# A change to a kernel

A Trainium2 kernel in raw Bass. Each change is traced through the code before it is run; then its result is given, and at the end why.

## The inputs

From the reference program:

~~~python
D_MODEL = 1024
BATCH = 1
SEQ = 256
DEPTH = 2
GRID_W = 64
CTX_LEN = 256
N_MIXERS = 4
Q_BLOCK = 128
ROPE_THETA = 10000.0
NORM_EPS = 1e-6
CONV_WIDTH = 31
CONV_PAD = CONV_WIDTH // 2
GQA_HEADS = 16
GQA_KV_HEADS = 4
GQA_GROUP = GQA_HEADS // GQA_KV_HEADS
GQA_HEAD_DIM = D_MODEL // GQA_HEADS
POOL_WINDOWS = (2, 4, 8, 16)
POOL_GROUP = D_MODEL // len(POOL_WINDOWS)
MLA_HEADS = 16
MLA_NOPE = 64
MLA_ROPE = 32
MLA_V = 64
MLA_QK = MLA_NOPE + MLA_ROPE
MLA_Q_LORA = 768
MLA_KV_LORA = 256
D_FF = 4 * D_MODEL
N_CONV = (DEPTH + 3) // N_MIXERS
N_GQA = (DEPTH + 2) // N_MIXERS
N_POOL = (DEPTH + 1) // N_MIXERS
N_MLA = DEPTH // N_MIXERS
MEM_LEN = 256
EPS = 1e-6
N_NORMS = 8
D_FF_2 = 2816
RW_HEADS = 8
RW_HEAD_DIM = 64
RW_WIDTH = RW_HEADS * RW_HEAD_DIM
RW_DECAY_RANK = 64
RW_AAA_RANK = 64
RW_GATE_RANK = 128
RW_LN_EPS = 64e-5
RW_SIZES = (RW_WIDTH, RW_WIDTH, RW_WIDTH, RW_DECAY_RANK, RW_AAA_RANK, RW_GATE_RANK)
RT_HEADS = 4
RT_KEY_DIM = 128
RT_VAL_DIM = 128
def setup_inputs(seed=0):
    out = dict(first_inputs(seed))
    for name, value in second_inputs(seed + 1).items():
        if name != "x":
            out[name + "_2"] = value
    return out
def setup_inputs(seed=0):
    import zlib
    import numpy as np
    out = dict(_drawn_inputs(seed))
    spreads = {}
    factors = {'conv_b_dw': 3.282,
     'conv_ln_b': 5.32,
     'gqa_q_norm': 8.0,
     'gqa_k_norm': 8.0,
     'rw_ln_g_2': 4.845,
     'rw_ln_b_2': 4.373,
     'rt_gn_g_2': 3.887,
     'rt_gn_b_2': 3.958,
     'dsa_q_norm_g_2': 6.167,
     'dsa_kv_norm_g_2': 8.0,
     'sc_conv_b_2': 48.675}
    for name, (base, spread) in spreads.items():
        noise = np.random.default_rng([zlib.crc32(name.encode()), seed]).standard_normal(out[name].shape)
        drawn = base * np.exp(spread * noise) if base else spread * noise
        out[name] = __import__('jax').numpy.asarray(drawn.astype(out[name].dtype))
    for name, factor in factors.items():
        out[name] = (out[name] * factor).astype(out[name].dtype)
    return out
~~~

## The kernel

This version passes the check below. Parts that the changes do not touch are left out, as marked.

~~~python
from contextlib import ExitStack, contextmanager
import numpy as np
import concourse.bass as bass
from concourse import mybir
F32 = mybir.dt.float32
F32R = mybir.dt.float32r
ACT = mybir.ActivationFunctionType
ALU = mybir.AluOpType
AX = mybir.AxisListType.X
P = 128
T = 256
D = 1024
KT = D // P
RING = 4
HALVES = 3
TURN = 12
FF1_TILES = 4096 // P
FF2_TILES = 2816 // P
M0_PANELS = 30
M1_PANELS = 17
# ... lines 21 to 30 stand in the diff
TOPK = 64
NEG = -1.0e30
TAKEN = -3.0e38
EPS = 1e-6
VECTORS = (
    [("c", 16), ("b_mod", 96), ("norm1", 16), ("norm2", 16), ("dw", TAPS * KT), ("dw_b", KT), ("ln_g", KT),
# ... lines 37 to 45 stand in the diff
        at[name] = (n, width)
        n += width
# ... lines 48 to 53 stand in the diff
    c = {"ident": np.eye(P, dtype=f), "ones": np.ones((P, P), f)}
    c["blk"] = (p[:, None] // 64 == p[None, :] // 64).astype(f)
    def rotation(half):
        m = np.zeros((P, P), f)
        for i in range(P):
            first = i % (2 * half) < half
# ... lines 60 to 90 left out
    c["causal"] = np.concatenate([np.where(s[None, :P] <= p[:, None], 0.0, NEG),
                                  np.where(s[None, :] <= P + p[:, None], 0.0, NEG)], 1)
    c["eps"] = np.tile(np.array([EPS, 64e-5, 0.0, 1.0]), (P, 1))
    return np.ascontiguousarray(np.concatenate([c[n].astype(f) for n, _ in CONSTS], 1))
# ... lines 95 to 120 stand in the diff
    add(k_panels(qkv[:, 1280:1536]), k_panels(qkv[:, :1024]))
    add(k_panels(a["gqa_w_o"][0]))
    mlp(1)
    def ffn(layer, which):
        gate, up = (k_panels(a[n][layer, which]) for n in ("ffn_w_gate_2", "ffn_w_up_2"))
        down = row_panels(a["ffn_w_down_2"][layer, which])
# ... lines 127 to 166 left out
    return np.ascontiguousarray(np.concatenate([v[n] for n, _ in VECTORS], 1))
# ... lines 168 to 171 left out
        self.key, self.eng, self.plan, self.n = key, eng, plan, 0
    def step(self, ins, name=None):
        self.n += 1
        if name is not None:
            self.plan[self.key, name] = self.n
    def base(self, name):
        self.plan[self.key, name] = self.n
    @contextmanager
    def loop(self, turns):
        start = self.n
        with self.eng.Fori(0, turns) as i:
            yield i
        self.n = start + (self.n - start) * turns
def build(nc, const, vec, xs, mem, weights, out, plan):
    with ExitStack() as ctx:
        def sb(name, *shape, dt=F32):
            return ctx.enter_context(nc.sbuf_tensor(name, [P, *shape], dt))
        def sem(name):
            return ctx.enter_context(nc.semaphore(name))
# ... lines 191 to 194 left out
        con = sb("con", CON_N)
        vecs = sb("vecs", VEC_N)
        X = sb("X", KT, 2 * T)
        H = sb("H", KT, 2 * T)
# ... lines 199 to 209 stand in the diff
        full = [sem(f"panel_full{s}") for s in range(RING)]
        natives_done = sem("natives_done")
        lowers_ready = sem("lowers_ready")
        uppers_ready = sem("uppers_ready")
        splits_used = sem("splits_used")
        pe_done, act_done, dve_done, pool_done = (sem(f"{k}_done") for k in ("pe", "act", "dve", "pool"))
        sems = {"pe": pe_done, "act": act_done, "dve": dve_done, "pool": pool_done, "native": natives_done,
                "split": splits_used}
        def at(key, name):
# ... lines 219 to 225 stand in the diff
            return con[:, start:start + width]
        def v(name, i=0, n=1):
            start, _ = VEC_AT[name]
            return vecs[:, start + i:start + i + n]
        def area(at, *shape):
# ... lines 231 to 233 left out
            if len(shape) == 2:
                ap = ap.rearrange("p (a b) -> p a b", a=shape[0])
            if len(shape) == 3:
# ... lines 237 to 250 stand in the diff
        LAT = slice(T, 2 * T)
        ACC = lambda k: ps[:, 4 + k // 2, (k % 2) * T:(k % 2 + 1) * T]
# ... lines 253 to 259 stand in the diff
        GV = area(4096, 4, 2 * P)
        GO = area(5120, KT, T)
# ... lines 262 to 266 left out
        SBI = area(12800, 2, T)
# ... lines 268 to 293 left out
        SU, GB = area(3104, 4, 260), area(4160, 4, T)
        DQ, QI, QL, CKT = area(5184, 4, T), area(6208, 4, T), area(7232, 8, T), area(9280, 2, P)
        RL, SCO, WK, BI, OL = area(9536, 2, T), area(13568, 2, T), area(14080, 2, T), area(14592, 2, T), area(15104, 8, T)
        TOP = small[:, 32:48].rearrange("p (t e) -> p t e", t=2)
        SHH = area(17152, 4, T)
# ... lines 299 to 303 left out
        XA_UNITS = [(h, t, 2) for h in range(4) for t in range(2)]
        DSA_UNITS = [(h, t, t + 1) for h in range(8) for t in range(2)]
# ... lines 306 to 311 stand in the diff
                    native, split = freed(n - RING)
                    if native:
                        sp.wait_ge(natives_done, native)
                    if split:
                        sp.wait_ge(lowers_ready, split)
                sp.dma_start(ring[:, n % RING, :], weights[n]).then_inc(full[n % RING], 16)
            for b in range(4):
                sp.wait_ge(pool_done if b else dve_done, at("pool" if b else "dve", f"f3_x{b}"))
                sp.dma_start(out[:, 2 * b:2 * b + 2, :], X[:, 2 * b:2 * b + 2, LAT]).then_inc(out_stored, 16)
            sp.wait_ge(out_stored, 64)
        @block.tensor
        def _(pe):
            s = Steps("pe", pe, plan)
# ... lines 325 to 331 stand in the diff
                pe.wait_ge(full[slot], value if i is None else 16 * (TURN // RING) * i + value)
                return ring[:, slot, :]
            def used(ins, name=None):
                ins.then_inc(natives_done, 1)
                if name is not None:
                    plan["native", name] = natives[0]
            def turns(n, count):
                panels[0] += (n - 1) * TURN
                count[0] += (n - 1) * TURN
# ... lines 341 to 346 left out
            def column_sums(bank, src, tiles, name, what=ones, wait=None):
                for k in range(tiles):
                    if wait:
                        pe.wait_ge(sems[wait[0]], at(wait[0], wait[1] + f"{k}"))
                    ins = pe.matmul(bank, what, src(k), start=(k == 0), stop=(k == tiles - 1))
                s.step(ins.then_inc(pe_done, 1), name)
# ... lines 353 to 384 left out
            def split_section(tag, size):
                plan["panel", tag], plan["split", tag] = panels[0], splits[0]
                sections.append((panels[0], size))
            def split_tile(dst, name, first=True, halves=lambda half, k: HS2[:, half, k, :]):
                w = split_panel()
                for k in range(KT):
                    ins = three_products(dst, w, slice(k * P, (k + 1) * P), halves(0, k), halves(1, k),
                                         first and k == 0, k == KT - 1)
                ins.then_inc(splits_used, 1)
                plan["split", name] = splits[0]
            def hidden_loop(tag, tiles, kinds):
# ... lines 396 to 434 left out
                for t in range(2 + n * body, tiles):
                    up(t)
                    plan["split", tag + ".last_up"] = splits[0]
# ... lines 438 to 473 stand in the diff
                else:
                    pe.wait_ge(act_done, at("act", "n0rms"))
# ... lines 476 to 507 stand in the diff
                    if u >= 2:
# ... lines 509 to 511 left out
                    s.step(pe.matmul(ps[:, 2 + u % 2, :], blk, SQ[:, u % 2, :], start=True, stop=True).then_inc(pe_done, 1), f"kq_sum{u}")
# ... lines 513 to 966 left out
            plan["panel", "total"] = panels[0]
            plan["split", "sections"] = tuple(sections)
# ... lines 969 to 976 stand in the diff
                for k in range(tiles):
                    if before:
                        before(k)
                    if wait:
                        act.wait_ge(sems[wait[0]], at(wait[0], wait[1].format(k)))
                    s.step(act.activation(dst(k), src(k), ACT.Square).then_inc(act_done, 1), f"{tag}sq{k}")
            def rms(tag, width, n, eps=eps6):
                act.wait_ge(pe_done, at("pe", tag + "sum"))
                s.step(act.activation(RS[:, 0, 0:width], ps[:, 2, 0:width], ACT.Sqrt, bias=eps, scale=1.0 / n).then_inc(act_done, 1),
                       tag + "rms")
            def mod_norm(tag, layer, which, segs, wait, last, shift=True, square=True, before=None):
# ... lines 988 to 993 left out
                for k in range(KT if shift else 0):
                    for g in segs:
                        act.wait_ge(dve_done, at("dve", f"{tag}g{k}_{g}"))
                        m = layer * 48 + 24 * which + k
                        ins = act.activation(H[:, k, g * T:(g + 1) * T], H[:, k, g * T:(g + 1) * T], ACT.Identity,
# ... lines 999 to 1005 stand in the diff
                    used = split - HALVES + 1
                    act.wait_ge(splits_used, used if i is None else used + i * TURN)
                act.copy(WS[:, split % HALVES, 0, :], ring[:, panel % RING, :]).then_inc(uppers_ready, 1)
            def uppers(tag, first, last):
                for n in range(first, last):
                    upper(tag, n)
            def first_uppers(tag):
                for n in range(HALVES):
                    upper(tag, n)
# ... lines 1015 to 1024 left out
            def hidden_act(tag, tiles, kinds, func, nxt=None):
# ... lines 1026 to 1052 left out
                        step_(2 + b, i)
                for t in range(2 + n * body, tiles):
# ... lines 1055 to 1091 stand in the diff
            first_uppers("pw2")
            for k in range(KT):
                act.wait_ge(dve_done, at("dve", f"ln_n{k}"))
                s.step(act.activation(H[:, k, :], CV[:, k, :], ACT.Silu, bias=v("ln_b", k), scale=v("ln_g", k)).then_inc(act_done, 1),
# ... lines 1096 to 1110 stand in the diff
                    act.wait_ge(dve_done, at("dve", f"kq_norm{u - 2}"))
                s.step(act.activation(KQR[:, u % 2, :], ps[:, 2 + u % 2, :], ACT.Sqrt, bias=eps6, scale=1.0 / 64).then_inc(act_done, 1),
# ... lines 1113 to 1338 left out
        def _(dve):
            s = Steps("dve", dve, plan)
            mod = lambda layer, which, k, g: MOD[:, layer * 48 + which * 8 + k, g:g + 1]
            def gain_shift(n, layer, gain, which):
                sc = MOD[:, layer * 48 + which * 8:layer * 48 + which * 8 + 8, :]
                s.step(dve.scalar_tensor_tensor(out=GS[:, n, :, :], in0=sc, scalar=1.0,
                                                in1=gain.unsqueeze(2).to_broadcast([P, KT, 2]),
                                                op0=ALU.add, op1=ALU.mult).then_inc(dve_done, 1))
            def invert(tag, width):
                dve.wait_ge(act_done, at("act", tag + "rms"))
                s.step(dve.reciprocal(RS[:, 0, 0:width], RS[:, 0, 0:width]).then_inc(dve_done, 1), tag + "inv")
                dve.wait_ge(dve_done, s.n)
            def mod_norm(tag, n, segs):
                t0 = min(segs) * T
                invert(tag, len(segs) * T)
                for k in range(KT):
                    for g in segs:
                        s.step(dve.scalar_tensor_tensor(
                            out=H[:, k, g * T:(g + 1) * T], in0=X[:, k, g * T:(g + 1) * T],
# ... lines 1358 to 1364 stand in the diff
            def first_lowers(tag):
                for n in range(HALVES):
                    lower(tag, n)
            def lowers(tag, first, last):
                for n in range(first, last):
                    lower(tag, n)
# ... lines 1371 to 1429 left out
            def gated_add(src, gate, k, g, name):
                s.step(dve.scalar_tensor_tensor(out=X[:, k, g * T:(g + 1) * T], in0=src, scalar=gate,
                                                in1=X[:, k, g * T:(g + 1) * T], op0=ALU.mult, op1=ALU.add).then_inc(dve_done, 1), name)
# ... lines 1433 to 1453 stand in the diff
                dve.wait_ge(act_done, at("act", f"sig{j}"))
# ... lines 1455 to 1479 stand in the diff
            for k in range(KT):
                s.step(dve.tensor_tensor(CV[:, k, :], CV[:, k, :], RS[:, 0, :], ALU.mult).then_inc(dve_done, 1), f"ln_n{k}")
            for k in range(KT):
# ... lines 1483 to 1518 stand in the diff
                    s.step(dve.reciprocal(KQR[:, u % 2, :], KQR[:, u % 2, :]).then_inc(dve_done, 1))
                    dve.wait_ge(dve_done, s.n)
# ... lines 1521 to 1532 left out
            def attention(tag, units, scale, out_src, out_dst, bias=None):
                for u in range(len(units) + 3):
                    if u < len(units):
                        L = units[u][2] * P
# ... lines 1537 to 1885 left out
            for t in range(2):
                L = (t + 1) * P
# ... lines 1888 to 1907 left out
            ffn("f3")
# ... lines 1909 to 1916 stand in the diff
                    cos = c("gqa_cos")[:, half * T:(half + 1) * T] if u < 4 else c("gqa_cos")[:, T:2 * T]
                    q = KQ[:, u, half * T:(half + 1) * T]
                    s.step(pool.tensor_tensor(q, q, cos, ALU.mult).then_inc(pool_done, 1))
# ... lines 1920 to 1970 left out
    plan = {}
    for _ in range(2):
        nc = bacc.Bacc("TRN2", target_bir_lowering=False, num_devices=1)
        ins = [nc.dram_tensor(n, arrays[n].shape, F32, kind="ExternalInput").ap() for n in arrays]
# ... lines 1975 to 1981 left out
    nc, _ = make(bacc, arrays)
    y = run(nc, [arrays], core_ids=[0]).results[0]["y"]
    return np.ascontiguousarray(y.transpose(2, 1, 0)).reshape(1, T, D)
~~~

## The check

Each version is built for the chip and then run in the instruction-level simulator with its race detector on. The run must end, and the outputs must be finite and agree with the reference within bounds. A version can fail by a data race, a semaphore race, a deadlock, NaN or inf, wrong values, a read of memory that it has not written, or a refusal by the build. The simulator fills memory that was never written with NaN and refuses most reads of bytes that still belong to an earlier tile.

## Change 1, to the kernel above

~~~diff
--- before.py
+++ after.py
@@ -21,10 +21,11 @@
 TAPS = 31
 PAD = TAPS // 2
 CHUNK = 512
-CHUNK_TILES = CHUNK // P
-CHUNK_PANELS = KT // 2
-FIRST_CHUNKS = 4
-MOD_CHUNKS = 24
+MOD_GROUPS = 6
+GROUP_PANELS = 2 * KT
+EARLY_TAPS = 10
+CONV_TILES = 8
+DIAGS = 8
 SEG = T + 2 * PAD
 RW_C = 64
 RW_LEVELS = 6
@@ -37,9 +38,10 @@
      ("ln_b", KT), ("gqa_q", 1), ("gqa_k", 1), ("norm_g", 128), ("mem_g", KT), ("rw_mu", 14), ("w0", 4), ("a0", 4),
      ("k_k", 4), ("k_a", 4), ("r_k", 4), ("rw_g", 4), ("rw_b", 4), ("rt_g", 4), ("rt_b", 4), ("dsa_q", 2),
      ("dsa_kv", 1), ("sc_w", 12), ("sc_b", 4)])
-CONSTS = [("ident", 128), ("ones", 128), ("blk", 128), ("gqa_rot", 128), ("rt_rot", 128), ("gqa_cos", 512),
+CONSTS = [("ident", 128), ("ones", 128), ("eps", 4), ("blk", 128), ("gqa_rot", 128), ("rt_rot", 128), ("gqa_cos", 512),
           ("gqa_sin", 512), ("rt_cos", 256), ("rt_sin", 256), ("rt_decay", 1024), ("rw_mask", 512),
-          ("rw_level", 128 * RW_LEVELS), ("causal", 384), ("eps", 4)]
+          ("rw_level", 128 * RW_LEVELS), ("causal", 384)]
+CON_HEAD = 260
 def columns(table):
     at, n = {}, 0
     for name, width in table:
@@ -48,6 +50,19 @@
     return at, n
 VEC_AT, VEC_N = columns(VECTORS)
 CON_AT, CON_N = columns(CONSTS)
+def first_stream():
+    mods, splits = "m" * GROUP_PANELS, "s" * (2 * KT)
+    order = mods + splits[:4]
+    for n in range(GROUP_PANELS):
+        order += "mm" + ("s" if n < 2 * KT - 4 else "")
+    return order + 3 * mods + "s" * KT
+FIRST = first_stream()
+NATIVE_AT = [n for n, kind in enumerate(FIRST) if kind == "m"]
+SPLIT_AT = [n for n, kind in enumerate(FIRST) if kind == "s"]
+MLP0 = []
+for quarter in range(4):
+    MLP0 += [("up", t) for t in range(8 * quarter + (quarter > 0), min(8 * quarter + 9, 32))]
+    MLP0 += [("down", 8 * quarter + j) for j in range(8)]
 def constant_arrays():
     f = np.float32
     p = np.arange(P)
@@ -95,26 +110,27 @@
 def k_panels(w):
     n = w.shape[1] // P
     return w.reshape(KT, P, n, P).transpose(2, 1, 0, 3).reshape(n, P, D)
-def column_panels(w):
-    n = w.shape[1] // CHUNK
-    return w.reshape(KT // 2, 2, P, n, CHUNK).transpose(3, 0, 2, 1, 4).reshape(-1, P, D)
+def group_panels(w):
+    n = w.shape[1] // (4 * CHUNK)
+    return w.reshape(KT, P, n, 2, D).transpose(2, 0, 3, 1, 4).reshape(-1, P, D)
 def row_panels(w):
     return w.reshape(-1, P, D)
 def weight_stream(a):
     out = []
     def add(*panels):
         out.extend(np.asarray(x).reshape(-1, P, D) for x in panels)
-    mod = np.concatenate([column_panels(a["w_mod"][0]), column_panels(a["w_mod"][1])])
-    add(mod[:FIRST_CHUNKS * CHUNK_PANELS])
+    mod = iter(np.concatenate([group_panels(a["w_mod"][0]), group_panels(a["w_mod"][1])]))
     pw1 = k_panels(a["conv_w_pw1"][0])
-    add(np.stack([pw1[:KT], pw1[KT:]], 1))
-    add(mod[FIRST_CHUNKS * CHUNK_PANELS:])
-    add(k_panels(a["conv_w_pw2"][0]))
+    split = iter(np.concatenate([np.stack([pw1[:KT], pw1[KT:]], 1).reshape(-1, P, D), k_panels(a["conv_w_pw2"][0])]))
+    for kind in FIRST:
+        add(next(mod if kind == "m" else split))
+    w_up, w_down = k_panels(a["w_ff1"][0]), a["w_ff2"][0].reshape(4, D, D)
+    w_down = np.concatenate([k_panels(w_down[q]) for q in range(4)])
+    for kind, n in MLP0:
+        add((w_up if kind == "up" else w_down)[n])
     def mlp(layer):
         up, down = k_panels(a["w_ff1"][layer]), row_panels(a["w_ff2"][layer])
         add(up[0:1], np.stack([up[1:], down[:-1]], 1), down[-1:])
-    mlp(0)
-    mlp(0)
     qkv = a["gqa_w_qkv"][0]
     keys = qkv[:, 1024:1280].reshape(D, 4, 1, 64)
     add(k_panels(np.concatenate([keys, keys], 2).reshape(D, 512)))
@@ -199,11 +215,10 @@
         RS = sb("RS", 2, 2 * T)
         MOD = sb("MOD", 96, 2)
         GS = sb("GS", 4, KT, 2)
-        SC = sb("SC", 16)
         small = sb("small", 64)
         ROOTS = small[:, 48:52]
         with ExitStack() as convolution:
-            convolution.enter_context(nc.sbuf_tensor("below", [P, 11264], F32))
+            HID = convolution.enter_context(nc.sbuf_tensor("HID", [P, 11, 2, 2 * T], F32R))
             CH = convolution.enter_context(nc.sbuf_tensor("CH", [P, 2, KT, 2 * T], F32R))
         arena = sb("arena", 22528)
         ps = ctx.enter_context(nc.psum_tensor("ps", [P, 8, 512], F32))
@@ -219,7 +234,7 @@
             return plan.get((key, name), 1)
         def after(key, name):
             return sems[key], at(key, name)
-        inputs_in = [sem(f"{n}_in") for n in ("con", "vec", "x", "mem")]
+        inputs_in = [sem(f"{n}_in") for n in ("con", "vec", "x", "mem", "con_rest")]
         out_stored = sem("out_stored")
         def c(name):
             start, width = CON_AT[name]
@@ -237,14 +252,15 @@
                 ap = ap.rearrange("p (a b c) -> p a b c", a=shape[0], b=shape[1])
             return ap
         def freed(n):
-            split = sum(min(max(n + 1 - start, 0), size) for start, size in plan.get(("split", "sections"), ()))
+            split = FIRST[:n + 1].count("s")
+            split += sum(min(max(n + 1 - start, 0), size) for start, size in plan.get(("split", "sections"), ()))
             return n + 1 - split, split
         def looped(tiles, per):
             return (tiles - 3) // (TURN // per)
         def after_up(t, kinds):
             return kinds - 1 if t == 0 else (kinds + 1) * t + kinds - 2
         TILE_STEPS = {1: (3, 1), 2: (5, 2)}
-        ACC_FREE = {"mlp0c": ("dve", "mlp0c.acc_free"), "mlp0l": ("dve", "mlp0l.acc_free"), "mlp1": ("dve", "mlp1.acc_free"),
+        ACC_FREE = {"mlp1": ("dve", "mlp1.acc_free"),
                     "f0": ("dve", "mlp1_x7"), "f1": ("act", "x0_scaled"), "f2": ("act", "f1_scaled"), "f3": ("act", "x1_scaled")}
         ident, ones, blk = c("ident"), c("ones"), c("blk")
         eps6, eps_rw = c("eps")[:, 0:1], c("eps")[:, 1:2]
@@ -253,7 +269,11 @@
         U = area(0, KT, 2, SEG)
         CV = area(4608, KT, 2 * T)
         SG = area(8704, 2, 2 * T)
-        ROWS = area(9728, 3, CHUNK)
+        ROWS = area(9728, 2, CHUNK)
+        SCP, DIAG = area(19456, KT, 32), area(19712, DIAGS, P)
+        RELU, RELU2 = area(19456, 2, 2 * T), area(20480, 2, 2 * T)
+        MOD_BANK = (6, 5, 6, 0, 6, 0)
+        TILE_BANK = (0, 1, 3, 4)
         HS, HT = area(0, 2, T), area(512, 2, T)
         SGT, SUT = area(1024, 2, T), area(1536, 2, T)
         KQ = area(0, 8, 2 * T)
@@ -306,6 +326,8 @@
         block = ctx.enter_context(nc.Block())
         @block.sync
         def _(sp):
+            sp.dma_start(vecs[:, :], vec).then_inc(inputs_in[1], 16)
+            sp.dma_start(con[:, 0:CON_HEAD], const[:, 0:CON_HEAD]).then_inc(inputs_in[0], 16)
             total = plan.get(("panel", "total"), RING)
             for n in range(total):
                 if n >= RING:
@@ -325,7 +347,7 @@
             panels, natives = [0], [0]
             sections = []
             def panel(i=None, back=0):
-                n = panels[0]
+                n = NATIVE_AT[natives[0]] if natives[0] < len(NATIVE_AT) else panels[0]
                 panels[0] += 1
                 natives[0] += 1
                 slot, value = n % RING, 16 * (n // RING + 1)
@@ -438,36 +460,50 @@
                     down(t - 1)
                 down(tiles - 1)
                 plan["split", tag + ".last"] = splits[0]
-            for q in range(2):
-                pe.wait_ge(inputs_in[q], 16)
-            def mod_rows(n, i=None):
-                for q in range(CHUNK_PANELS):
-                    w = panel(i)
-                    for k in range(2):
-                        c0 = 2 * (2 * q + k)
-                        ins = pe.matmul(ps[0:2, 4 + n % 3, :], SC[:, c0:c0 + 2], w[:, k * CHUNK:(k + 1) * CHUNK],
-                                        start=(q + k == 0), stop=(q == CHUNK_PANELS - 1 and k == 1))
-                    used(ins, f"mod_rows{n}")
-            def mod_turned(n, i=None):
-                copied = at("act", f"mod_row{n}")
-                pe.wait_ge(act_done, copied if i is None else copied + 3 * i)
-                for m in range(CHUNK_TILES):
-                    col = 2 * (CHUNK_TILES * n + m)
-                    dst = ps[:, 7, col:col + 2] if i is None else ps[:, 7, bass.ds(2 * CHUNK_TILES * 3 * i + col, 2)]
-                    ins = pe.matmul(dst, ROWS[0:2, n % 3, m * P:(m + 1) * P], ident[0:2, 0:2], start=True, stop=True)
-                s.step(ins.then_inc(pe_done, 1), f"mod_turned{n}")
+            def mod_panel(g, q):
+                k, right = q // 2, q % 2
+                w = panel()
+                if g and q == 0 and MOD_BANK[g] in MOD_BANK[:g]:
+                    pe.wait_ge(act_done, at("act", f"mod_row{g - 2}"))
+                if (g, q) == (3, 0):
+                    pe.wait_ge(dve_done, at("dve", f"glu{KT - 2}"))
+                for x in range(2):
+                    rows = slice(32 * (2 * right + x), 32 * (2 * right + x) + 32)
+                    ins = pe.matmul(ps[rows, MOD_BANK[g], :], SCP[:, k, :], w[:, x * CHUNK:(x + 1) * CHUNK], start=(k == 0),
+                                    stop=(k == KT - 1), skip_group_check=True)
+                used(ins, f"mod{g}")
+            def mod_turned(g):
+                pe.wait_ge(act_done, at("act", f"mod_row{g}"))
+                pick = ident.rearrange("p (c x) -> p c x", c=4)[:, :, 0:2]
+                for m in range(4):
+                    dst = ps[:, 7, 32 * g + 8 * m:32 * g + 8 * m + 8].rearrange("p (c x) -> p c x", c=4)
+                    ins = pe.matmul(dst, ROWS[:, g % 2, m * P:(m + 1) * P], pick, start=True, stop=True)
+                s.step(ins.then_inc(pe_done, 1), f"mod_turned{g}")
             def norm_sums(tag, t0, width):
                 column_sums(ps[:, 2, 0:width], lambda k: H[:, k, t0:t0 + width], KT, tag + "sum",
                             wait=("act", tag + "sq"))
+            def norm_sum(tag, k, key="act"):
+                pe.wait_ge(sems[key], at(key, f"{tag}sq{k}"))
+                ins = pe.matmul(ps[:, 2, :], ones, H[:, k, :], start=(k == 0), stop=(k == KT - 1), skip_group_check=True)
+                if k == KT - 1:
+                    s.step(ins.then_inc(pe_done, 1), tag + "sum")
+            pe.wait_ge(inputs_in[0], 16)
             pe.wait_ge(act_done, at("act", "silu_c"))
-            mod_rows(0)
-            for n in range(1, FIRST_CHUNKS):
-                mod_rows(n)
-                mod_turned(n - 1)
-            mod_turned(FIRST_CHUNKS - 1)
-            norm_sums("n0", 0, 2 * T)
+            for q in range(12):
+                mod_panel(0, q)
+            for b in range(4):
+                pe.wait_ge(dve_done, at("dve", f"n0_add{b}"))
+                ins = pe.matmul(ps[:, 2, :], ones, H[:, 2 * b, :], start=(b == 0), stop=(b == 3))
+            s.step(ins.then_inc(pe_done, 1), "n0sum")
+            for q in range(12, GROUP_PANELS):
+                mod_panel(0, q)
+            mod_turned(0)
             conv_halves = lambda half, k: CH[:, half, k, :]
-            split_section("pw1", 2 * KT)
+            rest = [(g, q) for g in range(1, MOD_GROUPS) for q in range(GROUP_PANELS)]
+            def mod_panels(first, last):
+                for g, q in rest[first:last]:
+                    mod_panel(g, q)
+            plan["panel", "pw1"], plan["split", "pw1"] = panels[0], splits[0]
             for j in range(KT):
                 if j >= 2:
                     pe.wait_ge(dve_done, at("dve", f"glu{j - 2}"))
@@ -476,32 +512,65 @@
                 if j == 0:
                     first_two((ps[:, 0, :], ps[:, 1, :]), (True, True), "pw1", conv_halves)
                     plan["split", "pw1_0_1"] = splits[0]
+                    mod_panels(0, 4)
                     continue
                 for q in range(2):
                     split_tile(ps[:, 2 * (j % 2) + q, :], f"pw1_{j}_{q}", True, conv_halves)
-            mod_turns = (MOD_CHUNKS - FIRST_CHUNKS) // 3
-            with s.loop(mod_turns) as i:
-                for n in range(FIRST_CHUNKS, FIRST_CHUNKS + 3):
-                    mod_rows(n, i)
-                    if n > FIRST_CHUNKS:
-                        mod_turned(n - 1, i)
-                mod_turned(FIRST_CHUNKS + 2, i)
-            turns(mod_turns, natives)
-            for n in range(FIRST_CHUNKS + 3 * mod_turns, MOD_CHUNKS):
-                mod_rows(n)
-                mod_turned(n)
-            column_sums(ps[:, 0, :], lambda k: CV[:, k, :], KT, "ln_mean", wait=("dve", "conv"))
+                    if (j, q) == (5, 0):
+                        mod_turned(1)
+                    mod_panels(4 * j + 2 * q, 4 * j + 2 * q + 2)
+            taps = [(tap, j) for tap in range(TAPS) for j in range(CONV_TILES, KT)]
+            def diagonal_tap(n):
+                tap, j = taps[n]
+                pe.wait_ge(act_done, at("act", f"diag{n}"))
+                if tap == 0:
+                    pe.wait_ge(dve_done, at("dve", f"glu{j}"))
+                ins = pe.matmul(ps[:, 4 + j - CONV_TILES, :].rearrange("p (g t) -> p g t", g=2), DIAG[:, n % DIAGS, :],
+                                U[:, j, :, tap:tap + T], start=(tap == 0), stop=(tap == TAPS - 1), skip_group_check=True)
+                s.step(ins.then_inc(pe_done, 1), f"tap{n}")
+            for n in range(3 * GROUP_PANELS):
+                mod_panels(32 + n, 33 + n)
+                for i in range(len(taps) * n // 48, len(taps) * (n + 1) // 48):
+                    diagonal_tap(i)
+                if n % GROUP_PANELS == 3:
+                    mod_turned(2 + n // GROUP_PANELS)
+            mod_turned(MOD_GROUPS - 1)
+            order = [*range(CONV_TILES - 2), *range(CONV_TILES, KT), CONV_TILES - 2, CONV_TILES - 1]
+            for n, k in enumerate(order):
+                pe.wait_ge(*after("dve" if k < CONV_TILES else "act", f"conv{k}"))
+                ins = pe.matmul(ps[:, 0, :], ones, CV[:, k, :], start=(n == 0), stop=(n == KT - 1))
+            s.step(ins.then_inc(pe_done, 1), "ln_mean")
             column_sums(ps[:, 2, :], lambda k: H[:, k, :], KT, "ln_var", wait=("act", "ln_sq"))
-            split_section("pw2", KT)
+            plan["panel", "pw2"], plan["split", "pw2"] = panels[0], splits[0]
             first_two((ps[:, 0, :], ps[:, 1, :]), (True, True), "pw2", conv_halves)
             plan["split", "pw2_0"], plan["split", "pw2_1"] = splits[0], splits[0]
             for j in range(2, KT):
                 pe.wait_ge(dve_done, at("dve", f"pw2_{j - 2}"))
                 split_tile(ps[:, j % 2, :], f"pw2_{j}", True, conv_halves)
-            norm_sums("n1", 0, 2 * T)
-            hidden_loop("mlp0c", FF1_TILES, 1)
-            hidden_loop("mlp0l", FF1_TILES, 1)
-            norm_sums("n2", 0, 2 * T)
+                norm_sum("n1", j - 2)
+            norm_sum("n1", KT - 2)
+            norm_sum("n1", KT - 1)
+            split_section("mlp0", len(MLP0))
+            for p, (kind, t) in enumerate(MLP0):
+                dst = ps[:, TILE_BANK[p % 4], :]
+                if p == 1:
+                    first_two((ps[:, 0, :], ps[:, 1, :]), (True, True), "mlp0", conv_halves)
+                if p < 2:
+                    continue
+                if p >= 4:
+                    pe.wait_ge(dve_done, at("dve", f"mlp0_e{p - 4}"))
+                if kind == "up":
+                    split_tile(dst, f"mlp0_{p}", True, conv_halves)
+                    continue
+                first, j = t - t % 8, t % 8
+                if j == 0:
+                    pe.wait_ge(dve_done, at("dve", f"mlp0_h{first + 7}"))
+                split_tile(dst, f"mlp0_{p}", True, lambda half, k: HID[:, (first + k) % 11, half, :])
+                if first == 24 and j >= 2:
+                    norm_sum("n2", j - 2)
+            norm_sum("n2", KT - 2)
+            norm_sum("n2", KT - 1)
+            pe.wait_ge(inputs_in[4], 16)
             def kq_rotated(u):
                 if u < 8:
                     pe.wait_ge(act_done, at("act", f"kq_sq{u}"))
@@ -969,8 +1038,6 @@
         @block.scalar
         def _(act):
             s = Steps("act", act, plan)
-            act.dma_start(con[:, :], const).then_inc(inputs_in[0], 16)
-            act.dma_start(vecs[:, :], vec).then_inc(inputs_in[1], 16)
             act.dma_start(X[:, :, :], xs).then_inc(inputs_in[2], 16)
             def squares(tag, src, dst, tiles, wait=None, before=None):
                 act.activation(small[:, 1:2], eps6, ACT.Sqrt)
@@ -999,7 +1066,8 @@
                                              bias=MOD[:, m, g:g + 1])
                         s.step(ins.then_inc(act_done, 1), f"{tag}h{k}" if g == segs[-1] else None)
             def upper(tag, n, i=None):
-                panel, split = at("panel", tag) + n, at("split", tag) + n
+                split = at("split", tag) + n
+                panel = SPLIT_AT[split] if split < len(SPLIT_AT) else at("panel", tag) + n
                 value = 16 * (panel // RING + 1)
                 act.wait_ge(full[panel % RING], value if i is None else value + i * 16 * (TURN // RING))
                 if i is not None or split >= HALVES:
@@ -1055,37 +1123,55 @@
                     step_(t)
                 if nxt:
                     uppers(nxt, 0, 2)
-            def mod_rows(n, i=None):
-                done = at("native", f"mod_rows{n}")
-                act.wait_ge(natives_done, done if i is None else done + TURN * i)
-                s.step(act.copy(ROWS[0:2, n % 3, :], ps[0:2, 4 + n % 3, :]).then_inc(act_done, 1), f"mod_row{n}")
+            def mod_row(g):
+                act.wait_ge(natives_done, at("native", f"mod{g}"))
+                if g >= 2:
+                    act.wait_ge(pe_done, at("pe", f"mod_turned{g - 2}"))
+                s.step(act.copy(ROWS[:, g % 2, :], ps[:, MOD_BANK[g], :]).then_inc(act_done, 1), f"mod_row{g}")
             act.wait_ge(inputs_in[1], 16)
-            s.step(act.activation(SC[:, :], v("c", 0, 16), ACT.Silu).then_inc(act_done, 1), "silu_c")
+            act.wait_ge(pool_done, at("pool", "silu_pad"))
+            s.step(act.activation(SCP[:, :, 0:2], v("c", 0, 16).rearrange("p (k g) -> p k g", g=2), ACT.Silu).then_inc(act_done, 1), "silu_c")
             act.wait_ge(inputs_in[0], 16)
             act.wait_ge(inputs_in[2], 16)
             squares("n0", lambda k: X[:, k, :], lambda k: H[:, k, :], KT)
-            for n in range(FIRST_CHUNKS):
-                mod_rows(n)
-            first_uppers("pw1")
-            mod_norm("n0", 0, 0, (0, 1), None, None, shift=False, square=False)
+            rms("n0", 2 * T, D)
+            mod_row(0)
+            uppers("pw1", 0, 2)
+            act.wait_ge(dve_done, at("dve", "n0_gain"))
             for k in range(KT):
+                act.wait_ge(dve_done, at("dve", f"n0_x{k}"))
                 for g in range(2):
-                    act.wait_ge(dve_done, at("dve", f"n0g{k}_{g}"))
-                    s.step(act.activation(CH[:, 0, k, g * T:(g + 1) * T], H[:, k, g * T:(g + 1) * T], ACT.Identity,
-                                          bias=MOD[:, k, g:g + 1]).then_inc(act_done, 1), f"pw1_u{k}_{g}")
-                plan["act", f"pw1_u{k}"] = s.n
+                    part = slice(g * T, (g + 1) * T)
+                    s.step(act.activation(CH[:, 0, k, part], H[:, k, part], ACT.Identity, bias=MOD[:, k, g:g + 1],
+                                          scale=GS[:, 0, k, g:g + 1]).then_inc(act_done, 1), f"pw1_u{k}")
+            upper("pw1", 2)
+            act.dma_start(con[:, CON_HEAD:CON_N], const[:, CON_HEAD:CON_N]).then_inc(inputs_in[4], 16)
             for j in range(KT):
                 uppers("pw1", 2 * j + 3, min(2 * j + 5, 2 * KT))
                 act.wait_ge(splits_used, at("split", f"pw1_{j}_1"))
                 if j >= 2:
                     act.wait_ge(dve_done, at("dve", f"glu{j - 2}"))
                 s.step(act.activation(SG[:, j % 2, :], ps[:, 2 * (j % 2) + 1, :], ACT.Sigmoid).then_inc(act_done, 1), f"sig{j}")
-            mod_turns = (MOD_CHUNKS - FIRST_CHUNKS) // 3
-            with s.loop(mod_turns) as i:
-                for n in range(FIRST_CHUNKS, FIRST_CHUNKS + 3):
-                    mod_rows(n, i)
-            for n in range(FIRST_CHUNKS + 3 * mod_turns, MOD_CHUNKS):
-                mod_rows(n)
+                if j == 4:
+                    mod_row(1)
+            taps = [(tap, j) for tap in range(TAPS) for j in range(CONV_TILES, KT)]
+            def diagonals(first, last):
+                for n in range(first, last):
+                    tap, j = taps[n]
+                    if n >= DIAGS:
+                        act.wait_ge(pe_done, at("pe", f"tap{n - DIAGS}"))
+                    s.step(act.activation(DIAG[:, n % DIAGS, :], ident, ACT.Identity, scale=v("dw", tap * KT + j)).then_inc(act_done, 1),
+                           f"diag{n}")
+            built = 0
+            for g in range(2, MOD_GROUPS):
+                lead = min(len(taps) * GROUP_PANELS * (g - 2) // 48 + 6, len(taps))
+                diagonals(built, lead)
+                built = lead
+                mod_row(g)
+            diagonals(built, len(taps))
+            for j in range(CONV_TILES, KT):
+                act.wait_ge(pe_done, at("pe", f"tap{len(taps) - 1}"))
+                s.step(act.activation(CV[:, j, :], ps[:, 4 + j - CONV_TILES, :], ACT.Identity, bias=v("dw_b", j)).then_inc(act_done, 1), f"conv{j}")
             squares("ln_", lambda k: CV[:, k, :], lambda k: H[:, k, :], KT, ("dve", "ln_c{}"))
             act.wait_ge(pe_done, at("pe", "ln_var"))
             s.step(act.activation(RS[:, 0, :], ps[:, 2, :], ACT.Sqrt, bias=eps6, scale=1.0 / D).then_inc(act_done, 1), "ln_rms")
@@ -1096,15 +1182,37 @@
                        f"ln_h{k}")
                 act.wait_ge(act_done, s.n)
                 s.step(act.copy(CH[:, 0, k, :], H[:, k, :]).then_inc(act_done, 1), f"pw2_u{k}")
-            next_upper = lambda k: upper("pw2", k + HALVES) if k + HALVES < KT else upper("mlp0c", k + HALVES - KT)
-            mod_norm("n1", 0, 1, (0, 1), ("dve", "pw2_{}"), None, shift=False, before=next_upper)
+            act.activation(small[:, 1:2], eps6, ACT.Sqrt)
+            for k in range(KT):
+                if k + HALVES < KT:
+                    upper("pw2", k + HALVES)
+                else:
+                    upper("mlp0", k + HALVES - KT)
+                act.wait_ge(dve_done, at("dve", f"pw2_{k}"))
+                s.step(act.activation(H[:, k, :], X[:, k, :], ACT.Square).then_inc(act_done, 1), f"n1sq{k}")
+            rms("n1", 2 * T, D)
             mlp_shift = lambda layer, g: (lambda k: MOD[:, layer * 48 + 24 + k, g:g + 1])
-            input_uppers("mlp0c", lambda k: H[:, k, 0:T], "n1g{}_0", None, mlp_shift(0, 0))
-            hidden_act("mlp0c", FF1_TILES, 1, ACT.Relu)
-            input_uppers("mlp0l", lambda k: H[:, k, LAT], "n1g{}_1", "mlp0c.last_up", mlp_shift(0, 1))
-            first_uppers("mlp0l")
-            hidden_act("mlp0l", FF1_TILES, 1, ACT.Relu)
-            mod_norm("n2", 1, 0, (0, 1), ("dve", "mlp0l_x{}"), ("split", "mlp0l.last"))
+            for k in range(KT):
+                for g in range(2):
+                    part = slice(g * T, (g + 1) * T)
+                    act.wait_ge(dve_done, at("dve", f"n1g{k}_{g}"))
+                    s.step(act.activation(CH[:, 0, k, part], H[:, k, part], ACT.Identity, bias=mlp_shift(0, g)(k)).then_inc(act_done, 1),
+                           f"mlp0_u{k}")
+            def last_square(k):
+                act.wait_ge(dve_done, at("dve", f"mlp0_x{k}"))
+                s.step(act.activation(H[:, k, :], X[:, k, :], ACT.Square).then_inc(act_done, 1), f"n2sq{k}")
+            for p, (kind, t) in enumerate(MLP0):
+                if kind == "up":
+                    act.wait_ge(splits_used, at("split", "mlp0") + max(p + 1, 2))
+                    if t >= 2:
+                        act.wait_ge(dve_done, at("dve", f"mlp0_r{t - 2}"))
+                    s.step(act.activation(RELU[:, t % 2, :], ps[:, TILE_BANK[p % 4], :], ACT.Relu).then_inc(act_done, 1), f"mlp0_r{t}")
+                if p + HALVES < len(MLP0):
+                    upper("mlp0", p + HALVES)
+                if kind == "down" and t > 24:
+                    last_square(t - 25)
+            last_square(KT - 1)
+            mod_norm("n2", 1, 0, (0, 1), None, None, square=False)
             def kq_rms(u):
                 act.wait_ge(pe_done, at("pe", f"kq_sum{u}"))
                 if u >= 2:
@@ -1358,7 +1466,8 @@
                             scalar=GS[:, n, k, g:g + 1], in1=RS[:, 0, g * T - t0:(g + 1) * T - t0],
                             op0=ALU.mult, op1=ALU.mult).then_inc(dve_done, 1), f"{tag}g{k}_{g}")
             def lower(tag, n, i=None):
-                panel, split = at("panel", tag) + n, at("split", tag) + n
+                split = at("split", tag) + n
+                panel = SPLIT_AT[split] if split < len(SPLIT_AT) else at("panel", tag) + n
                 dve.wait_ge(uppers_ready, split + 1 if i is None else split + 1 + i * TURN)
                 dve.tensor_tensor(WS[:, split % HALVES, 1, :], ring[:, panel % RING, :],
                                   WS[:, split % HALVES, 0, :].bitcast(F32), ALU.subtract).then_inc(lowers_ready, 1)
@@ -1433,21 +1542,49 @@
             dve.wait_ge(inputs_in[1], 16)
             for n, which in enumerate((1, 7, 9, 15)):
                 s.step(dve.tensor_scalar(HG[:, n, :], v("norm_g", which * 8, 8), 0.5, None, ALU.mult).then_inc(dve_done, 1), "half_gains")
-            dve.wait_ge(pe_done, at("pe", f"mod_turned{FIRST_CHUNKS - 1}"))
-            s.step(dve.tensor_tensor(MOD[:, 0:16, :], ps[:, 7, 0:32].rearrange("p (m g) -> p m g", g=2),
-                                     v("b_mod", 0, 16).unsqueeze(2).to_broadcast([P, 16, 2]), ALU.add).then_inc(dve_done, 1), "mod_first")
+            def mod_add(g):
+                dve.wait_ge(pe_done, at("pe", f"mod_turned{g}"))
+                turned = ps[:, 7, 32 * g:32 * g + 32].rearrange("p (m c x) -> p c m x", m=4, c=4)
+                bias = v("b_mod", 16 * g, 16).rearrange("p (c m) -> p c m", c=4).unsqueeze(3).to_broadcast([P, 4, 4, 2])
+                s.step(dve.tensor_tensor(MOD[:, 16 * g:16 * g + 16, :].rearrange("p (c m) x -> p c m x", c=4), turned, bias,
+                                         ALU.add).then_inc(dve_done, 1))
+            for b in range(4):
+                dve.wait_ge(act_done, at("act", f"n0sq{2 * b + 1}"))
+                s.step(dve.tensor_tensor(H[:, 2 * b, :], H[:, 2 * b, :], H[:, 2 * b + 1, :], ALU.add).then_inc(dve_done, 1), f"n0_add{b}")
+            invert("n0", 2 * T)
+            for k in range(KT):
+                s.step(dve.tensor_tensor(H[:, k, :], X[:, k, :], RS[:, 0, :], ALU.mult).then_inc(dve_done, 1), f"n0_x{k}")
+            mod_add(0)
             dve.wait_ge(dve_done, s.n)
             gain_shift(0, 0, v("norm1", 0, 8), 1)
-            dve.wait_ge(inputs_in[2], 16)
-            first_lowers("pw1")
-            mod_norm("n0", 0, (0, 1))
+            plan["dve", "n0_gain"] = s.n
+            lowers("pw1", 0, 2)
+            dve.wait_ge(dve_done, at("dve", "n0_gain"))
             for k in range(KT):
                 for g in range(2):
                     part = slice(g * T, (g + 1) * T)
-                    dve.wait_ge(act_done, at("act", f"pw1_u{k}_{g}"))
-                    s.step(dve.scalar_tensor_tensor(out=CH[:, 1, k, part], in0=H[:, k, part], scalar=mod(0, 0, k, g),
-                                                    in1=CH[:, 0, k, part].bitcast(F32), op0=ALU.add,
-                                                    op1=ALU.subtract).then_inc(dve_done, 1), f"pw1_l{k}")
+                    s.step(dve.tensor_scalar(CV[:, k, part], H[:, k, part], GS[:, 0, k, g:g + 1], mod(0, 0, k, g), ALU.mult,
+                                             ALU.add).then_inc(dve_done, 1))
+                dve.wait_ge(act_done, at("act", f"pw1_u{k}"))
+                dve.wait_ge(dve_done, s.n)
+                s.step(dve.tensor_tensor(CH[:, 1, k, :], CV[:, k, :], CH[:, 0, k, :].bitcast(F32), ALU.subtract).then_inc(dve_done, 1),
+                       f"pw1_l{k}")
+            lower("pw1", 2)
+            cv = lambda j: CV[:, j, :].rearrange("p (g t) -> p g t", g=2)
+            taps = [(tap, j) for j0 in range(0, CONV_TILES, 2) for tap in range(TAPS) for j in (j0, j0 + 1)]
+            def convolve(first, last):
+                for tap, j in taps[first:last]:
+                    src = U[:, j, :, tap:tap + T]
+                    w = v("dw", tap * KT + j)
+                    if tap == 0:
+                        dve.wait_ge(dve_done, at("dve", f"glu{j}"))
+                        ins = dve.tensor_scalar(cv(j), src, w, v("dw_b", j), ALU.mult, ALU.add)
+                    else:
+                        dve.wait_ge(dve_done, at("dve", f"tap{tap - 1}_{j}"))
+                        ins = dve.scalar_tensor_tensor(out=cv(j), in0=src, scalar=w, in1=cv(j), op0=ALU.mult, op1=ALU.add)
+                    s.step(ins.then_inc(dve_done, 1), f"tap{tap}_{j}")
+                    if tap == TAPS - 1:
+                        plan["dve", f"conv{j}"] = s.n
             dve.wait_ge(pool_done, at("pool", "pad"))
             for j in range(KT):
                 lowers("pw1", 2 * j + 3, min(2 * j + 5, 2 * KT))
@@ -1455,25 +1592,23 @@
                 s.step(dve.tensor_tensor(U[:, j, :, PAD:PAD + T],
                                          ps[:, 2 * (j % 2), :].rearrange("p (g t) -> p g t", g=2),
                                          SG[:, j % 2, :].rearrange("p (g t) -> p g t", g=2), ALU.mult).then_inc(dve_done, 1), f"glu{j}")
-            cv = lambda j: CV[:, j, :].rearrange("p (g t) -> p g t", g=2)
-            for j0 in range(0, KT, 2):
-                for tap in range(TAPS):
-                    for j in (j0, j0 + 1):
-                        src = U[:, j, :, tap:tap + T]
-                        w = v("dw", tap * KT + j)
-                        dve.wait_ge(dve_done, s.n - 1)
-                        if tap == 0:
-                            ins = dve.tensor_scalar(cv(j), src, w, v("dw_b", j), ALU.mult, ALU.add)
-                        else:
-                            ins = dve.scalar_tensor_tensor(out=cv(j), in0=src, scalar=w, in1=cv(j),
-                                                           op0=ALU.mult, op1=ALU.add)
-                        s.step(ins.then_inc(dve_done, 1), f"conv{j}" if tap == TAPS - 1 else None)
+                if j >= 2:
+                    convolve(EARLY_TAPS * (j - 2), EARLY_TAPS * (j - 1))
+            convolve(EARLY_TAPS * (KT - 2), len(taps))
             dve.wait_ge(pe_done, at("pe", "ln_mean"))
             s.step(dve.tensor_scalar(RS[:, 1, :], ps[:, 0, :], 1.0 / D, None, ALU.mult).then_inc(dve_done, 1))
             dve.wait_ge(dve_done, s.n)
+            for k in range(CONV_TILES, KT):
+                dve.wait_ge(act_done, at("act", f"conv{k}"))
             for k in range(KT):
                 s.step(dve.tensor_tensor(CV[:, k, :], CV[:, k, :], RS[:, 1, :], ALU.subtract).then_inc(dve_done, 1), f"ln_c{k}")
             first_lowers("pw2")
+            for g in range(1, MOD_GROUPS):
+                mod_add(g)
+            dve.wait_ge(dve_done, s.n)
+            gain_shift(1, 0, v("norm2", 0, 8), 4)
+            gain_shift(2, 1, v("norm1", 8, 8), 1)
+            gain_shift(3, 1, v("norm2", 8, 8), 4)
             dve.wait_ge(act_done, at("act", "ln_rms"))
             s.step(dve.reciprocal(RS[:, 0, :], RS[:, 0, :]).then_inc(dve_done, 1))
             dve.wait_ge(dve_done, s.n)
@@ -1483,36 +1618,43 @@
                 dve.wait_ge(act_done, at("act", f"pw2_u{k}"))
                 s.step(dve.tensor_tensor(CH[:, 1, k, :], H[:, k, :], CH[:, 0, k, :].bitcast(F32),
                                          ALU.subtract).then_inc(dve_done, 1), f"pw2_l{k}")
-            dve.wait_ge(pe_done, at("pe", f"mod_turned{MOD_CHUNKS - 1}"))
-            s.step(dve.tensor_tensor(MOD[:, 16:96, :], ps[:, 7, 32:192].rearrange("p (m g) -> p m g", g=2),
-                                     v("b_mod", 16, 80).unsqueeze(2).to_broadcast([P, 80, 2]), ALU.add).then_inc(dve_done, 1), "mod_rest")
-            dve.wait_ge(dve_done, s.n)
-            gain_shift(1, 0, v("norm2", 0, 8), 4)
-            gain_shift(2, 1, v("norm1", 8, 8), 1)
-            gain_shift(3, 1, v("norm2", 8, 8), 4)
             for j in range(KT):
                 if j + HALVES < KT:
                     lower("pw2", j + HALVES)
                 else:
-                    lower("mlp0c", j + HALVES - KT)
+                    lower("mlp0", j + HALVES - KT)
                 dve.wait_ge(splits_used, at("split", f"pw2_{j}"))
                 gated_add(ps[:, j % 2, 0:T], mod(0, 2, j, 0), j, 0, None)
                 gated_add(ps[:, j % 2, T:2 * T], mod(0, 2, j, 1), j, 1, f"pw2_{j}")
             mod_norm("n1", 1, (0, 1))
-            s.base("mlp0c.acc_free")
-            input_lowers("mlp0c", lambda k: H[:, k, 0:T], lambda k: mod(0, 3, k, 0))
-            hidden_dve("mlp0c", FF1_TILES, 1)
-            input_lowers("mlp0l", lambda k: H[:, k, LAT], lambda k: mod(0, 3, k, 1))
-            first_lowers("mlp0l")
-            dve.wait_ge(splits_used, at("split", "mlp0c.last"))
             for k in range(KT):
-                gated_add(ACC(k), mod(0, 5, k, 0), k, 0, f"mlp0c_x{k}")
-            s.base("mlp0l.acc_free")
-            hidden_dve("mlp0l", FF1_TILES, 1)
-            dve.wait_ge(splits_used, at("split", "mlp0l.last"))
-            for k in range(KT):
-                gated_add(ACC(k), mod(0, 5, k, 1), k, 1, f"mlp0l_x{k}")
+                dve.wait_ge(act_done, at("act", f"mlp0_u{k}"))
+                for g in range(2):
+                    part = slice(g * T, (g + 1) * T)
+                    s.step(dve.scalar_tensor_tensor(out=CH[:, 1, k, part], in0=H[:, k, part], scalar=mod(0, 3, k, g),
+                                                    in1=CH[:, 0, k, part].bitcast(F32), op0=ALU.add,
+                                                    op1=ALU.subtract).then_inc(dve_done, 1), f"mlp0_l{k}")
+            for p, (kind, t) in enumerate(MLP0):
+                got = ps[:, TILE_BANK[p % 4], :]
+                if kind == "up":
+                    slot = t % 11
+                    dve.wait_ge(act_done, at("act", f"mlp0_r{t}"))
+                    s.step(dve.tensor_tensor(RELU2[:, t % 2, :], RELU[:, t % 2, :], got, ALU.mult).then_inc(dve_done, 1), f"mlp0_r{t}")
+                    plan["dve", f"mlp0_e{p}"] = s.n
+                    dve.wait_ge(dve_done, s.n)
+                    s.step(dve.tensor_copy(HID[:, slot, 0, :], RELU2[:, t % 2, :]).then_inc(dve_done, 1))
+                    dve.wait_ge(dve_done, s.n)
+                    s.step(dve.tensor_tensor(HID[:, slot, 1, :], RELU2[:, t % 2, :], HID[:, slot, 0, :].bitcast(F32),
+                                             ALU.subtract).then_inc(dve_done, 1), f"mlp0_h{t}")
+                else:
+                    dve.wait_ge(splits_used, at("split", "mlp0") + p + 1)
+                    for g in range(2):
+                        gated_add(got[:, g * T:(g + 1) * T], mod(0, 5, t % 8, g), t % 8, g, f"mlp0_x{t % 8}" if t >= 24 else None)
+                    plan["dve", f"mlp0_e{p}"] = s.n
+                if p + HALVES < len(MLP0):
+                    lower("mlp0", p + HALVES)
             mod_norm("n2", 2, (0, 1))
+            dve.wait_ge(inputs_in[4], 16)
             for u in range(10):
                 if u < 8:
                     dve.wait_ge(act_done, at("act", f"kq_rms{u}"))
@@ -1909,8 +2051,9 @@
         @block.gpsimd
         def _(pool):
             s = Steps("pool", pool, plan)
+            s.step(pool.memset(SCP, 0.0).then_inc(pool_done, 1), "silu_pad")
             s.step(pool.memset(U[:, :, :, :], 0.0).then_inc(pool_done, 1), "pad")
-            pool.wait_ge(inputs_in[0], 16)
+            pool.wait_ge(inputs_in[4], 16)
             for u in range(8):
                 pool.wait_ge(pe_done, at("pe", f"kq_rot{u}"))
                 for half in range(2):
~~~

### Trace

1. Hunks in order.
- Constants: `CONV_TILES = 8`, `DIAGS = 8`, `EARLY_TAPS = 10`. CONSTS moves `eps` into a 260-column head.
- FIRST, NATIVE_AT, SPLIT_AT and MLP0 define the new panel order; the weight stream is rebuilt to match.
- SC is dropped. `below` becomes HID [11,2,512]. A fifth input semaphore, `con_rest`, is added.
- `freed` counts FIRST. New areas are SCP, DIAG, RELU and RELU2; ROWS shrinks to two slots, and MOD_BANK and TILE_BANK list PSUM banks.
- SP loads vecs and the con head. PE gets column-tiled mod groups, n0 sums, interleaved pw1, ln_mean, per-tile n1/n2 sums and a merged mlp0.
- ACT and DVE are rewritten to match. Pool clears SCP and waits on `inputs_in[4]`.

2. FIRST has 16 m, 4 s, 16 turns of "mm" with an s in the first 12, then 48 m and 8 s. That is 96 m and 24 s, 120 panels. PE takes 16 + 5·16 = 96 natives and 16 + 8 splits. `group_panels` emits (group, k, right), so panel q = 2k+right matches `k, right = q // 2, q % 2`. MLP0 has 9+8+8+7 = 32 ups and 32 downs, with base panel 120 and base split 24.

3. Can interleaved pw1 starve the four-slot ring? Split 4+n sits at panel 22+3n; mod panels 2n and 2n+1 sit at 20+3n and 21+3n. At j=0, PE runs splits 0 and 1, then panels 20, 21, 23, 24. Panel 24 needs `freed(20)`: 17 natives and 4 lowers. Upper 3 needs `splits_used` 1, already reached. In general, after split s, panel 21+3s needs `freed(17+3s)`, whose newest split is s+2. Its upper needs only s splits used. For s=2j+1 that is split 2j+3, which ACT and DVE handle at the head of iteration j, before `sig{j}`. For s=15 no later split is needed. The order makes progress.

4. Does `CONV_TILES = 8` break loops over `range(CONV_TILES, KT)`? On PE and ACT `taps` is empty, `lead` is min(…,0)=0, and no diagonal or `tap-1` name is asked for. DIAG is never touched. DVE's list has 4·31·2 = 248 entries. Early calls run 0–10 up to 50–60, all tiles 0 and 1, whose glu are done; the rest runs 60–248. Each tap after tap 0 waits on `tap{tap-1}_{j}`, which covers same-engine reads; `conv{j}` is recorded at tap 30. `order` becomes 0–5, 6, 7, all awaited on DVE.

5. Mod rows. SCP is zeroed by Pool ("silu_pad"), ACT fills columns 0:2 after that wait, and PE waits `silu_c`. Each matmul is K=128, M=32 into one quadrant, four quadrants in all, so all 128 partitions of the bank are written and ROWS holds no NaN. The PSUM page clears bits per bank and quadrant, so k==0 starts in different quadrants do not harm each other.

`pick` selects columns 32c+x, giving row 32c+x; c is 512-column block c of the group, and MOD index 16g+4c+m agrees with the `(c m)` view. All three operands have at most three free dims.

6. Mod bank reuse. Banks are 6,5,6,0,6,0. Group 2 waits mod_row0, group 4 mod_row2, group 5 mod_row3. Group 3 first takes bank 0, last used by pw1 j=6; the line waiting `glu{KT - 2}` closes that. ROWS slot g%2 waits `mod_turned{g - 2}`. Turned 1 comes at (5,0), after group 1 ended at split 7; its row copy follows sig4, which needs only split 9. `ln_mean` in bank 0 follows `mod_turned(5)`, hence mod_row5. DVE reads bank 7 for group 0 before any pw1 lower, and for the others after `ln_mean`, so PE is not writing it then.

7. First norm. DVE's `inputs_in[2]` wait is gone. Is X ready for `n0_x`? DVE waits n0sq1, 3, 5, 7, and ACT squares only after its own `inputs_in[2]` wait, so X has landed. `n0_add` runs before PE's four matmuls; H is overwritten only after `invert`, which needs n0rms, hence n0sum. ACT reads MOD and GS after `n0_gain`. CV serves as scratch for the full-precision value, with `dve_done` waited before the subtract; later tap 0 waits `glu`, a later count.

8. Constants. ident 128 + ones 128 + eps 4 = 260, equal to CON_HEAD. blk and the rotary tables are in the rest; PE, DVE and Pool each wait `inputs_in[4]` before the key/query part. Later ACT code is left out; ACT itself issues that load.

9. pw2 and n1. After tile j PE waits `n1sq{j-2}`. ACT iteration j-2 first does upper j+1, needing tile j-2 done, then `pw2_{j-2}`. DVE does lower j+1 after that upper. For k=5..7 the uppers are mlp0 0..2 (splits 24..26), needing 22..24 used. No cycle. Bank 2 was read by ln_rms beforehand. MOD and GS for norm2 are ready before pw2's lowers end.

10. mlp0 banks. Tiles cycle 0,1,3,4; from p=4 PE waits `mlp0_e{p - 4}`. For an up, e is set after DVE's product, which itself waits ACT's relu of that bank, so both readers are done and are never there together. RELU slot t%2 waits `mlp0_r{t-2}`. p=0 waits 26 splits, covering `first_two`. ACT's CH rewrite follows n1rms, so pw2's reads are over.

11. HID has 11 slots, and Vector's up branch, which writes them, has no wait of its own on `splits_used` against PE's down reads. Does tile 11 overwrite slot 0 too early? Tile 11 is position 19; quarter 0's downs are positions 9–16. DVE writes only after ACT saw `splits_used` reach 24+20, and matmuls complete in program order per the Trainium skill's tensor engine page, so those reads ended. Tile 17 (position 33, slot 6) follows quarter 1's downs at 25–32; tile 19 takes slot 8 from tile 8, also finished. Tile 24 (position 40, slot 2) displaces 13. Safe.

HID lies over arena 0–11264 (U, CV, SG, ROWS), all dead by then; HID plus CH end at 19456, where RELU starts, over spent SCP.

12. Downs: panel 8q+j holds rows of quarter q, matched by `HID[(first + k) % 11]`; PE waits `mlp0_h{first+7}`. X gains gate·partial four times, which sums to the full product; the ups between quarters hold `dve_done` waits that order the read-modify-writes.

n2: PE after down j waits n2sq{j-2}, which ACT issues at down j-1 after an upper needing only finished tiles. `last_square(KT - 1)` supplies the eighth, and the sum is named n2sum, as `rms` expects.

13. Hidden references to removed names (`mlp0l`) in left-out lines cannot be checked. No printed line yields a fault. The riskiest new access is the HID slot overwrite, closed by `act.wait_ge(splits_used, at("split", "mlp0") + max(p + 1, 2))`. The forecast is a pass.

Verdict before the run: it passes the check (chance of passing: 85 in 100).

### Result

The version passed the check. It also gave the right result on a Trainium2 chip.

## Why change 1 passed

A near version deadlocked:

~~~text
DeadlockException: Deadlock detected!
simulate(): machine quiescent with 20 timeline(s) still parked — deadlock:
  core 0 I-12790: parked on SemWait { wait: SyncWait { sync_type: semaphore, id: 110, ant_name: Some("dve_done"), wait_mode: sem_ge_imm, wait_value: Some(335), wait_reg: None }, receive_overhead_ns: 8 }
  core 0 I-15813: parked on SemWait { wait: SyncWait { sync_type: semaphore, id: 106, ant_name: Some("uppers_ready"), wait_mode: sem_ge_imm, wait_value: Some(20), wait_reg: None }, receive_overhead_ns: 7 }
[cut]
~~~

From that version to this one:

~~~diff
--- before.py
+++ after.py
@@ -1185,10 +1185,10 @@
             act.activation(small[:, 1:2], eps6, ACT.Sqrt)
             for k in range(KT):
-                act.wait_ge(dve_done, at("dve", f"pw2_{k}"))
-                s.step(act.activation(H[:, k, :], X[:, k, :], ACT.Square).then_inc(act_done, 1), f"n1sq{k}")
                 if k + HALVES < KT:
                     upper("pw2", k + HALVES)
                 else:
                     upper("mlp0", k + HALVES - KT)
+                act.wait_ge(dve_done, at("dve", f"pw2_{k}"))
+                s.step(act.activation(H[:, k, :], X[:, k, :], ACT.Square).then_inc(act_done, 1), f"n1sq{k}")
             rms("n1", 2 * T, D)
             mlp_shift = lambda layer, g: (lambda k: MOD[:, layer * 48 + 24 + k, g:g + 1])
~~~

The place that the near version broke is the second pointwise convolution, where Scalar hands upper halves of split panels to Vector and Vector hands residual adds back to Scalar. In Vector's iteration j, `lower("pw2", j + HALVES)` comes before the adds that count `pw2_{j}`, and `lower` waits on `uppers_ready`. Scalar must therefore issue `upper("pw2", k + HALVES)` before `act.wait_ge(dve_done, at("dve", f"pw2_{k}"))`. The passing version does.

The near version puts the wait and the square first, and its message fits k = 0 exactly. The pw2 splits start at 16, so `lower("pw2", 3)` handles split 19 and waits for `uppers_ready` 20, the value printed. Counting Vector's steps gives 333 after the eight `pw2_l` steps, and the two adds of tile 0 make 335, the printed `dve_done` wait. So Scalar waits for adds that sit behind Vector's wait, and Vector waits for a copy that sits behind Scalar's. The message gives the values; the code gives the cycle.

In the passing order the upper waits for its panel and for `splits_used` 17, which PE's work on the first two tiles gives without Scalar's square. The rule comes from the code: an engine must not wait for a step that another engine queues behind a wait on its own later instruction.

The trace in hindsight. Step 9 decided it: "ACT iteration j-2 first does upper j+1, needing tile j-2 done", then "DVE does lower j+1 after that upper". That is the order the near version reversed. One general claim is too wide: in step 3, the places of mod panels 2n and 2n+1 and "panel 21+3s" hold only up to n = s = 12, because the turns of `FIRST` from n = 12 on carry no "s". After splits 13, 14 and 15 PE ends at panels 59, 61 and 63; the newest split that these need is 15, whose upper needs 13 splits used, so the step's conclusion stands. The recount agrees on 120 panels, 24 splits, 22 to 24 used for the three mlp0 uppers, and position 19 for tile 11.

Step 13 named the HID overwrite as the riskiest access; the only failing run shown concerns step 9's handoff instead. Step 8 rested partly on left-out Scalar lines: "ACT itself issues that load" shows no completion. Step 13 left possible `mlp0l` uses in left-out lines open. The result settles that the build and simulator accept both; the chip run gave the right result.

To carry over. When a prefetch copy and a wait on the consumer's result share one engine's loop, check that the copy comes first wherever the consumer waits for that copy before producing the result; count both semaphore values for the first trip.
